# A change to a kernel

A Trainium2 kernel in Tile. Each change is traced through the code before it is run; then its result is given, and at the end why.

## The inputs

From the reference program:

~~~python
D_MODEL = 1024
BATCH = 1
SEQ = 256
DEPTH = 2
CTX_LEN = 256
GRID_W = 64
M_WIDTH = D_MODEL // 2
M_HEAD_DIM = 128
M_HEADS = M_WIDTH // M_HEAD_DIM
N_WIDTH = D_MODEL - M_WIDTH
N_HEAD_DIM = 64
N_HEADS = N_WIDTH // N_HEAD_DIM
MIX_WIDTH = M_WIDTH + N_WIDTH
G_COLS = 4 * M_HEADS
Q_COLS = 2 * M_WIDTH + N_WIDTH
KV_COLS = 2 * M_WIDTH + G_COLS + 2 * N_WIDTH
N_IN = Q_COLS + KV_COLS
CONV_WIDTH = 3
CHUNK = 128
WIN_H = 8
WIN_W = 16
ROPE_AXIS_DIM = M_HEAD_DIM // 2
ROPE_BASE = 10000.0
N_EXPERTS = 16
N_GROUPS = 4
EXPERTS_PER_GROUP = N_EXPERTS // N_GROUPS
TOP_K = 2
MOE_D_FF = 512
NORM_EPS = 1e-6
F_BIAS_LO = 3.0
F_BIAS_HI = 6.0
kernel_name = "hybrid_mlstm_natten_grouped_moe_dit"
_drawn_inputs = setup_inputs
def setup_inputs(seed: int = 0) -> dict:
    key = jax.random.key(seed)
    ks = jax.random.split(key, 24)
    f32 = jnp.float32
    def nrm(k, shape, s):
        return jax.random.normal(k, shape, f32) * s
    gate_base = jnp.concatenate([jnp.zeros((M_HEADS,), f32), jnp.linspace(F_BIAS_LO, F_BIAS_HI, M_HEADS),
                                 jnp.zeros((M_HEADS,), f32), jnp.linspace(F_BIAS_LO, F_BIAS_HI, M_HEADS)])
    return {
        "x": nrm(ks[0], (BATCH, SEQ, D_MODEL), 1.0),
        "c": nrm(ks[1], (BATCH, D_MODEL), 1.0),
        "ctx": nrm(ks[2], (BATCH, CTX_LEN, D_MODEL), 1.0),
        "c_ctx": nrm(ks[3], (D_MODEL,), 1.0),
        "ada_w": nrm(ks[4], (DEPTH, D_MODEL, 6 * D_MODEL), 0.5 * D_MODEL ** -0.5),
        "ada_b": nrm(ks[5], (DEPTH, 6 * D_MODEL), 0.02),
        "norm1_w": 1.0 + nrm(ks[6], (DEPTH, D_MODEL), 0.02),
        "w_in": nrm(ks[7], (DEPTH, D_MODEL, N_IN), D_MODEL ** -0.5),
        "conv_w": nrm(ks[8], (DEPTH, CONV_WIDTH, 2 * M_WIDTH), CONV_WIDTH ** -0.5),
        "conv_b": nrm(ks[9], (DEPTH, 2 * M_WIDTH), 0.02),
        "gate_b": gate_base[None, :] + nrm(ks[10], (DEPTH, G_COLS), 0.1),
        "mnorm_w": 1.0 + nrm(ks[11], (DEPTH, M_WIDTH), 0.02),
        "rpb": nrm(ks[12], (DEPTH, N_HEADS, 2 * WIN_H - 1, 2 * WIN_W - 1), 0.1),
        "w_out": nrm(ks[13], (DEPTH, MIX_WIDTH, D_MODEL), MIX_WIDTH ** -0.5),
        "norm2_w": 1.0 + nrm(ks[14], (DEPTH, D_MODEL), 0.02),
        "router_w": nrm(ks[15], (D_MODEL, N_EXPERTS), D_MODEL ** -0.5),
        "router_b": nrm(ks[16], (N_EXPERTS,), 0.01),
        "exp_w1": nrm(ks[17], (DEPTH, N_EXPERTS, D_MODEL, MOE_D_FF), D_MODEL ** -0.5),
        "exp_w3": nrm(ks[18], (DEPTH, N_EXPERTS, D_MODEL, MOE_D_FF), D_MODEL ** -0.5),
        "exp_w2": nrm(ks[19], (DEPTH, N_EXPERTS, MOE_D_FF, D_MODEL), MOE_D_FF ** -0.5),
        "final_norm_w": 1.0 + nrm(ks[20], (D_MODEL,), 0.02),
    }
def setup_inputs(seed=0):
    import zlib
    import numpy as np
    out = dict(_drawn_inputs(seed))
    spreads = {}
    factors = {'norm1_w': 8.0, 'conv_b': 44.52, 'mnorm_w': 5.593, 'rpb': 8.0, 'final_norm_w': 8.817}
    for name, (base, spread) in spreads.items():
        noise = np.random.default_rng([zlib.crc32(name.encode()), seed]).standard_normal(out[name].shape)
        drawn = base * np.exp(spread * noise) if base else spread * noise
        out[name] = jnp.asarray(drawn.astype(out[name].dtype))
    for name, factor in factors.items():
        out[name] = (out[name] * factor).astype(out[name].dtype)
    return out
~~~

## The kernel

This version passes the check below. Parts that the changes do not touch are left out, as marked.

~~~python
import itertools
from contextlib import ExitStack
import numpy as np
import concourse.bass as bass
import concourse.tile as tile
from concourse import mybir
from concourse.bass import ds
F32 = mybir.dt.float32
F32R = mybir.dt.float32r
BF = mybir.dt.bfloat16
I32 = mybir.dt.int32
AF = mybir.ActivationFunctionType
# ... lines 13 to 17 left out
D = 1024
KT = D // P
# ... lines 20 to 24 left out
NE = 16
# ... lines 26 to 31 left out
B = 64
# ... lines 33 to 40 left out
def weave(main, fill, per):
    due = 0.0
    for i, _ in enumerate(main):
        due += per(i) if callable(per) else per
        while due >= 1:
            due -= 1
            if next(fill, None) is None:
# ... lines 48 to 64 left out
class Stream:
# ... lines 66 to 72 left out
    def next(self, ahead=None):
        ahead = self.ahead if ahead is None else ahead
# ... lines 75 to 82 left out
class Kernel:
# ... lines 84 to 88 left out
    def constants(self):
        nc, p, a = self.nc, self.pers, self.a
        cc = self.work.tile([P, 2, KT], F32, name="ccol")
        nc.sync.dma_start(cc, a["c_cols"])
        self.svec = p.tile([P, KT, 62], F32, name="svec")
# ... lines 94 to 97 left out
        self.ident = p.tile([P, P], F32, name="ident")
        nc.vector.tensor_scalar(self.ident, jp, 0.0, None, op0=ALU.is_equal)
# ... lines 100 to 120 left out
        slots = self.work.tile([P, 512], F32, name="slots_f", tag="t2", bufs=T2)[:, :P]
        nc.gpsimd.iota(slots, pattern=[[1, P]], base=0, channel_multiplier=0,
                       allow_small_or_imprecise_dtypes=True)
        self.slots = p.tile([P, P], F32, name="slots")
# ... lines 125 to 131 left out
    def router_constants(self):
        nc, p, a = self.nc, self.pers, self.a
        self.rw = p.tile([P, KT, 32], F32, name="rw")
# ... lines 135 to 147 left out
        t = pool.tile([P, 4, 512], F32, name="raw").rearrange("p a b -> p (a b)")
        (queue or self.nc.sync).dma_start(t, src)
        return t.rearrange("p (k n) -> p k n", n=n)
    def split(self, raw, k, n=2):
        pool = self.hilos[self.nhilo % len(self.hilos)]
        self.nhilo += 1
        hi = pool.tile([P, 2, 512], F32R, name="whi")
        lo = pool.tile([P, 2, 512], F32R, name="wlo")
# ... lines 156 to 158 left out
    def ps(self, dt=F32):
        return self.psum.tile([P, 512], dt, name="ps")
# ... lines 161 to 172 left out
    def ada_chunk(self, acc, raws, i, first, last):
        parts = [raw[:, k] for raw in raws for k in range(raw.shape[1])]
        for k in range(KT):
            q = k % 4
            self.nc.tensor.matmul(acc[q * 32:(q + 1) * 32], self.svec[:, k, 30 - 2 * i:62 - 2 * i], parts[k],
                                  start=first and k < 4, stop=last and k >= 4,
                                  tile_position=(0, 32 * q), skip_group_check=True)
    def ada_norm1(self, l, out, raws):
        nc = self.nc
        n1 = self.work.tile([P, KT], F32, name="n1w")
# ... lines 183 to 186 left out
        S = self.pers.tile([P, KT, 2], F32, name=f"n1S{l}")
        A = self.pers.tile([P, KT, 2], F32, name=f"n1A{l}")
        out[l] = (A, S)
        for half in range(2):
            b = self.ada_bias(l, half, 2, 2) if half else b
            for c0 in (0,) if l or half else (0, 256):
# ... lines 193 to 203 left out
                for j in range(m):
                    nc.tensor.matmul(acc[:, 4 * j:4 * j + 4], part[:, j * P:(j + 1) * P], self.selrow[:, 0:4],
                                     start=True, stop=True, skip_group_check=True)
# ... lines 207 to 209 left out
                nc.vector.scalar_tensor_tensor(A[:, k:k + m], p3[:, :, 1], 1.0, bcast(n1[:, k:k + m, None], [P, m, 2]),
# ... lines 211 to 222 left out
        ps = acc
# ... lines 224 to 228 left out
        ps = self.ps()
# ... lines 230 to 254 left out
    def norm1_T(self, r_, use, rows=None):
# ... lines 256 to 258 left out
        for i in range(2):
            r = rows[i] if rows else self.rstd_row(g0 + i)
# ... lines 261 to 263 left out
        for k in range(0, KT, 2):
            pt = self.ps()
            p3 = pt.rearrange("p (j t) -> p j t", j=2)
            for jj in range(2):
                c = (k + jj) % 4 * P
                for i in range(2):
                    nc.tensor.transpose(p3[:, jj, i * P:(i + 1) * P], xs[i][(k + jj) // 4][:, c:c + P], self.ident)
            use(k, p3)
    def norm1_mod(self, l, k, r_, src):
        nc = self.nc
        A, S = self.ada_out[l]
        s = slice(0, 256) if r_ else slice(256, 512)
        hf = self.work.tile([P, 2, 256], F32, name="hf", tag="t2", bufs=T2)
        for jj in range(2):
            a, b = A[:, k + jj, r_:r_ + 1], S[:, k + jj, r_:r_ + 1]
# ... lines 279 to 285 left out
    def proj_T(self, st, tok, evac):
        nc = self.nc
        acc = None
        for k2 in range(4):
            hi, lo = st.next()
            acc = acc or [self.ps() for _ in range(4)]
            for kk in range(2):
                k = k2 * 2 + kk
                for i in range(4):
# ... lines 295 to 298 left out
                    nc.tensor.matmul(o, lo[:, kk, s], self.hh[:, k, tok], start=False, stop=k == KT - 1)
# ... lines 300 to 302 left out
    def proj_tok(self, st, tiles, evac):
        nc = self.nc
        acc = None
        for k2 in range(4):
            hi, lo = st.next()
            acc = acc or {g: self.ps() for g in tiles}
            for kk in range(2):
                k = k2 * 2 + kk
                for g in tiles:
# ... lines 312 to 314 left out
                    nc.tensor.matmul(acc[g], self.hh[:, k, s], lo[:, kk], start=False, stop=k == KT - 1)
# ... lines 316 to 319 left out
    def proj_gates(self, l, out):
        nc = self.nc
        v8 = lambda t: t.rearrange("p a b -> p (a b)")[:, :KT * P].rearrange("p (k m) -> p k m", k=KT)
        w = v8(self.raw.tile([P, 4, 512], F32, name="raw"))
        nc.sync.dma_start(w, self.a["w_gates"][l])
        yield True
        hi = v8(self.hilo.tile([P, 2, 512], F32R, name="whi"))
        lo = v8(self.hilo.tile([P, 2, 512], F32R, name="wlo"))
        nc.scalar.copy(hi, w)
        nc.vector.tensor_tensor(lo, w, hi.bitcast(F32), op=ALU.subtract)
        ps = self.ps()
        out.append(ps)
        for k in range(KT):
            nc.tensor.matmul(ps, hi[:, k], self.hh[:, k], start=k == 0, stop=False)
            nc.tensor.matmul(ps, hi[:, k], self.hl[:, k], start=False, stop=False)
            nc.tensor.matmul(ps, lo[:, k], self.hh[:, k], start=False, stop=k == KT - 1)
            if k == 3:
                yield True
    def conv(self, l, accs, dst, ctx, k_side):
        nc, w = self.nc, self.work
        g0 = 0 if ctx else 1
        Y = []
        for i, ps in enumerate(accs):
# ... lines 343 to 369 left out
    def gates(self, l, got):
        nc, w, m = self.nc, self.work, self.mix
        ps = got[0]
        gb = w.tile([64, 2], F32, name="gb")
        nc.gpsimd.dma_start(gb, self.a["gate_cols"][l])
        I = w.tile([P, 512], F32, name="gI", tag="t2", bufs=T2)[:64]
# ... lines 376 to 385 left out
        I, Fr = I[:R], Fr[:R]
# ... lines 387 to 403 left out
        mm = m.tile([R, 8], F32, name="gm")
        nc.vector.memset(mm, 0.0)
        for c in range(4):
            s = slice(c * P, (c + 1) * P)
            nc.vector.tensor_tensor_scan(M[:, s], a[:, s], a[:, s], mm[:, c:c + 1], op0=ALU.max, op1=ALU.max)
            e = c * P + P - 1
            nc.vector.tensor_tensor(mm[:, c + 1:c + 2], M[:, e:e + 1], b[:, e:e + 1], op=ALU.add)
# ... lines 411 to 418 left out
        nc.vector.tensor_tensor(wf.rearrange("p (c t) -> p c t", c=4), bcast(mm[:, 0:4, None], [R, 4, P]),
# ... lines 420 to 423 left out
        at = w.tile([P, 512], F32, name="gat", tag="t2", bufs=T2)[:64]
# ... lines 425 to 432 left out
        yield "rows"
        pe = self.ps()
        for g in range(4):
            nc.tensor.matmul(pe[:, g * 64:g * 64 + 64], en[:, g * P:(g + 1) * P], self.ident[:64, :64],
                             start=True, stop=True, skip_group_check=True)
            nc.tensor.matmul(pe[:, 256 + g * 64:320 + g * 64], at[:, g * P:(g + 1) * P], self.ident[:64, :64],
                             start=True, stop=True, skip_group_check=True)
# ... lines 440 to 450 left out
        self.G = NM, WI, enm, wold
    def mlstm_head(self, h, lat_only):
        nc, w = self.nc, self.work
        NM, WI, enm, wold = self.G
        rev = lambda ap: ap.rearrange("p (g t) -> p g t", g=2)[:, :, ::-1]
        tiles = (2, 3) if lat_only else (0, 1, 2, 3)
# ... lines 457 to 459 left out
        for d in range(2):
# ... lines 461 to 470 left out
            wt = w.tile([P, 4, 1], F32, name="wtok", bufs=4)
            e = P - 1 if d == 0 else 0
            nc.vector.tensor_copy(wt, dt[:, :, e:e + 1])
            WT.append(wt)
# ... lines 475 to 483 left out
        for g in range(4):
            s = slice(g * P, (g + 1) * P)
            if g in tiles:
                nc.tensor.matmul(pqk[:, s], self.kT[:, h, s], self.qT[:, h, s], start=True, stop=True,
                                 skip_group_check=True)
            nc.tensor.transpose(pk[:, s], self.kT[:, h, s], self.ident)
# ... lines 490 to 497 left out
        for d in range(2):
            dh = d * 4 + h
            pu = self.ps()
            for c in range(3):
                g = ORDER[d][c]
                nc.tensor.matmul(pu[:, c * 129:c * 129 + 129], KW[d][:, g], self.vt[:, g, h], start=True, stop=True,
                                 skip_group_check=True)
# ... lines 505 to 511 left out
        for d in range(2):
            for half in ((1,) if lat_only else (0, 1)):
                po = self.ps()
                for gi in range(2):
# ... lines 516 to 519 left out
                    nc.tensor.matmul(o, DT[d][:, g], self.vt[:, g, h], start=True, stop=not c, skip_group_check=True)
                    if c:
                        nc.tensor.matmul(o, WB[d][:, s], CS[d][:, c - 1], start=False, stop=True,
                                         skip_group_check=True)
# ... lines 524 to 539 left out
    def attention(self, l, tiles, done):
# ... lines 541 to 543 left out
        def scores(g, i):
# ... lines 545 to 548 left out
            if lat and i % 2 == 0:
                self.B = w.tile([P, 64, 4, 4], F32, name="rpbt", tag="t4", bufs=T4)
                src = self.a["rpb_rows"]
                for r2 in range(2):
                    r = (g - 2) * 2 + r2
                    off = src.offset + ((l * 4 + r) * 2 + i // 2) * 127 * 16
                    with self.tc.issue_after(self.powed.ins):
                        nc.gpsimd.dma_start(self.B[r2 * 64:(r2 + 1) * 64].rearrange("p a b c -> p (a b c)"),
# ... lines 557 to 562 left out
            for j in range(2):
                h, S = 2 * i + j, psS[j]
                if lat:
                    bias = self.mixn.tile([P, 4, 64], F32, name="nbias", bufs=2)
                    nc.gpsimd.tensor_tensor(bias, self.B[:, ::-1, :, h % 4].rearrange("p c r -> p r c"), self.winmask,
# ... lines 568 to 576 left out
        def turn(g, i, ps):
            nk = 4 if g >= 2 else 2
            n = nk * P
            out = []
            for j, p in enumerate(ps):
                pT = self.ps()
                for k in range(nk):
                    nc.tensor.transpose(pT[:, k * P:(k + 1) * P], p[:, k * P:(k + 1) * P], self.ident)
                t = self.att.tile([P, 512], F32, name="prT")
                (nc.vector.tensor_copy if j and i % 2 else nc.scalar.copy)(t[:, :n], pT[:, :n])
                out.append(t)
            return out
        def values(g, i, ts):
# ... lines 590 to 593 left out
            for k in range(nk):
                for j in range(2):
                    h, o = 2 * i + j, slice(64 * j, 64 * j + 64)
                    nc.tensor.matmul(pO[o, i * P:(i + 1) * P], self.nv[:, k, h * 64:(h + 1) * 64],
                                     ts[j][:, k * P:(k + 1) * P], start=k == 0, stop=k == nk - 1,
                                     tile_position=(0, 64 * j), skip_group_check=True)
            if i == 3:
# ... lines 601 to 603 left out
                for h in range(8):
                    o = 64 * (h % 2)
                    nc.tensor.matmul(pR[o:o + 64, h // 2 * P:h // 2 * P + P], bcast(rs[:, h:h + 1], [P, 64]), self.ident,
                                     start=True, stop=True, tile_position=(0, o), skip_group_check=True)
                done(g, pO, pR)
        ps, ts = {}, {}
        for u in range(len(units) + 2):
# ... lines 611 to 614 left out
            if 0 <= u - 1 < len(units):
                ts[u - 1] = turn(*units[u - 1], ps.pop(u - 1))
            yield True
    def transposed(self, src, dst_hi, dst_lo, s, full=None):
        nc = self.nc
        n = src.shape[1] // P
        for kg in range(0, n, 4):
            m = min(4, n - kg)
            pt = self.ps()
            for j in range(m):
                nc.tensor.transpose(pt[:, j * P:(j + 1) * P], src[:, (kg + j) * P:(kg + j + 1) * P], self.ident)
            p3 = pt[:, :m * P].rearrange("p (k t) -> p k t", k=m)
# ... lines 627 to 629 left out
    def mixer(self, l):
        nc, tc, a = self.nc, self.tc, self.a
        last = l == DEPTH - 1
        tiles = (2, 3) if last else (0, 1, 2, 3)
        tok = slice(256, 512) if last else slice(0, 512)
        mp = lambda n, side=None: tc.tile_pool(name=f"{n}{l}", bufs=1, side=side, reuse_waits="tile")
        with mp("mixA") as m:
            hh = m.tile([P, KT, 512], F32R, name="hh")
            hl = m.tile([P, KT, 512], F32R, name="hl")
# ... lines 639 to 649 left out
            with tc.tile_pool(name=f"rawF{l}", bufs=2, reuse_waits="tile") as rawF, \
# ... lines 651 to 653 left out
                with ExitStack() as held:
                    for i in (self.yread, *self.lat_done) if l else ():
                        held.enter_context(tc.issue_after(i.ins))
                    self.mixer_front(l, got, pg, st, tok)
            self.raws, self.hilos = [self.raw], [self.hilo]
            with mp("mixN") as mn:
# ... lines 660 to 696 left out
                def mo():
# ... lines 698 to 704 left out
                    mt.extend((m.tile([P, KT, 512], F32R, name="hh"), m.tile([P, KT, 512], F32R, name="hl")))
# ... lines 706 to 731 left out
    def mixer_front(self, l, got, pg, st, tok):
# ... lines 733 to 752 left out
        if l == 0:
# ... lines 754 to 757 left out
            def mod(*ks):
                for k in ks:
# ... lines 760 to 792 left out
        else:
# ... lines 794 to 798 left out
            with self.tc.issue_after(self.modded.ins):
# ... lines 800 to 805 left out
        rows = False
        for _ in q:
            rows = rows or next(gates) == "rows"
        for i, _ in enumerate(k):
            if i == 0:
                next(convs[0])
            for _ in range(l + 1):
                rows = rows or next(gates) == "rows"
        while not rows:
            rows = next(gates) == "rows"
# ... lines 816 to 828 left out
    def out_proj(self, l, tiles, mh, ml, pool):
        nc, w = self.nc, self.a["w_out"]
        st = Stream(self, [w[l, half, q] for half in range(2) for q in range(2)])
        def mm(acc, g, k2, part):
            hi, lo = part
            s = slice(g * P, (g + 1) * P)
            for kk in range(2):
# ... lines 836 to 838 left out
                nc.tensor.matmul(acc, mh[:, k, s], lo[:, kk], start=False, stop=k == KT - 1)
# ... lines 840 to 856 left out
        for k2 in range(4):
            part = st.next()
            acc = acc or {g: self.ps() for g in tiles}
            for g in tiles:
                mm(acc[g], g, k2, part)
# ... lines 862 to 873 left out
        for n, g in enumerate(tiles):
            acc = self.ps()
            for k2 in range(4):
                mm(acc, g, k2, parts[k2])
# ... lines 878 to 898 left out
        if not l:
            with self.tc.issue_after(self.scored.ins):
                self.route_slots(l, 0)
        if l:
            self.acc = [[self.ps() for _ in range(2)] for _ in tiles]
            with self.tc.issue_after(self.scored.ins):
                for i, t in enumerate(tiles):
                    for h in range(2):
                        nc.tensor.matmul(self.acc[i][h], self.ident, self.X[:, t, h * 512:(h + 1) * 512], start=True,
                                         stop=False, skip_group_check=True)
# ... lines 909 to 926 left out
    def norm2_cols(self, l, tiles):
# ... lines 928 to 942 left out
        n2 = m.tile([P, KT], F32, name="n2w")
# ... lines 944 to 947 left out
        for b in range(4):
            nc.tensor.matmul(cols[:, b * 16:b * 16 + 16], self.mods[:, b * P:(b + 1) * P], self.modselr, start=True,
                             stop=True, skip_group_check=True)
        c3 = cols[:, :64].rearrange("p (b i) -> p b i", b=4)
        A = m.tile([P, KT, 2], F32, name="A2c")
        S = m.tile([P, KT, 2], F32, name="S2c")
        for half in range(2):
# ... lines 955 to 957 left out
            nc.vector.scalar_tensor_tensor(A[:, k], c3[:, :, 8 + i:10 + i], 1.0, bcast(n2[:, k, None], [P, 4, 2]),
                                           op0=ALU.add, op1=ALU.mult)
        self.rwA = {}
        for r in kinds:
            self.rwA[r] = m.tile([P, KT, 32], F32, name=f"rwA{r}")
            nc.vector.tensor_tensor(self.rwA[r], self.rw, bcast(A[:, :, r:r + 1], [P, KT, 32]), op=ALU.mult)
        for k in range(KT):
            q = k % 4
            nc.tensor.matmul(cols[32 * q:32 * q + 32, 64:66], self.rw[:, k], S[:, k], start=k < 4, stop=k >= 4,
                             tile_position=(0, 32 * q), skip_group_check=True)
        part = m.tile([P, 2], F32, name="rwS")
        nc.vector.tensor_copy(part, cols[:, 64:66])
        for r in range(2):
            nc.tensor.matmul(cols[:, 128 + r * NE:128 + (r + 1) * NE], bcast(part[:, r:r + 1], [P, P]),
                             self.selrow[:, :NE], start=True, stop=True, skip_group_check=True)
# ... lines 973 to 981 left out
    def norm2_turn(self, g, kg):
        nc = self.nc
        pt = self.ps()
        for j in range(4):
            k = kg * 4 + j
            nc.tensor.transpose(pt[:, j * P:(j + 1) * P], self.X[:, g, k * P:(k + 1) * P], self.ident)
        hT = self.work.tile([P, 4, P], F32, name="h2T", tag="t2", bufs=T2)
        self.turned = (nc.scalar.copy if kg else nc.vector.tensor_copy)(hT, pt.rearrange("p (k t) -> p k t", k=4))
        self.h2T[g, kg] = hT
    def norm2_logits(self, l, g, kg):
# ... lines 992 to 996 left out
        for q in range(4):
            nc.tensor.matmul(pl[32 * q:32 * q + 32, :P], self.rwA[r][:, kg * 4 + q], self.h2T[g, kg][:, q], start=kg == 0,
                             stop=kg == 1, tile_position=(0, 32 * q), skip_group_check=True)
# ... lines 1000 to 1005 left out
        self.scored = nc.tensor.matmul(pl[:, P:P + NE], part, self.selrow[:, :NE], start=True, stop=True,
                                       skip_group_check=True)
# ... lines 1008 to 1031 left out
    def norm2_parts(self, g):
        with self.tc.issue_after(self.chosen.ins) if g == 3 else ExitStack():
# ... lines 1034 to 1049 left out
    def load_rows(self, u):
# ... lines 1051 to 1055 left out
        rows = []
        for i, n in enumerate(("whi", "wlo")):
            t = pool.tile([P, 2, 512], F32, name=n)
            self.nc.sync.dma_start(t.rearrange("p k n -> p (k n)"), u[:, i * 1024:(i + 1) * 1024])
            rows += [t[:, 0], t[:, 1]]
        return rows
    def prefetch(self, n, queue=None):
        while len(self.loaded) < n:
            u = next(self.units, None)
            if u is None:
                break
            self.loaded.append(self.load_rows(u) if self.whole else self.load(u, queue))
    def take(self, n):
        self.prefetch(n)
        u, self.loaded = self.loaded[:n], self.loaded[n:]
        return u
    def moe(self, l):
        nc, tc, a = self.nc, self.tc, self.a
        tiles = (2, 3) if l else (0, 1, 2, 3)
        nt = len(tiles)
        with tc.tile_pool(name=f"moe{l}", bufs=1, reuse_waits="tile") as m, \
                tc.tile_pool(name=f"moe2{l}", bufs=2, reuse_waits="tile") as m2, \
                tc.tile_pool(name=f"raw{l}", bufs=RAW2[l], reuse_waits="tile") as raw2, \
                ExitStack() as rest:
# ... lines 1080 to 1084 left out
            else:
                hilo2 = rest.enter_context(tc.tile_pool(name=f"hilo{l}", bufs=HILO2, reuse_waits="tile"))
# ... lines 1087 to 1090 left out
            with tc.issue_after(self.scored.ins):
# ... lines 1092 to 1103 left out
            else:
                self.experts(l, nt, R, self.hd, self.yd, mod5)
                self.raws = [self.raw]
                with tc.issue_after(self.yread.ins):
# ... lines 1108 to 1123 left out
    def route_tiles(self, l, i):
# ... lines 1125 to 1166 left out
        G = nc.gpsimd
        both, wt = t("both", [2, NE]), t("wt", [2])
        with self.tc.issue_after(self.chosen.ins):
            for j in each:
                G.tensor_tensor(both[:, j], O[:, i + j], bcast(sc[:, j, None, :], [P, 2, NE]), op=ALU.mult)
                nc.scalar.activation(R["gw"][:, i + j], both[:, j], AF.Copy, accum_out=wt[:, j, 0:1])
            V.reciprocal(wt[:, :, 1], wt[:, :, 0])
            for j in each:
                nc.scalar.mul(R["gw"][:, i + j], both[:, j], wt[:, j, 1:2])
                if l:
                    G.tensor_tensor(R["gate"][:, i + j], R["gw"][:, i + j, 0], R["gw"][:, i + j, 1], op=ALU.add)
# ... lines 1178 to 1189 left out
            V.tensor_reduce(R["slot"][:, w], both, axis=AX.X, op=ALU.add)
            for j in range(n):
                self.slotted(i + j)
    def earlier(self, i, pp):
        nc, R = self.nc, self.R
        for j in range(i + 1):
            nc.tensor.matmul(pp, self.tri if j == i else self.onesb, R["ind"][:, j], start=j == 0,
                             stop=j == i, skip_group_check=True)
# ... lines 1198 to 1204 left out
    def dispatch(self, tag=""):
# ... lines 1206 to 1209 left out
        for i, c in each:
            self.routed_mm = nc.tensor.matmul(pd[:, 0:2 * NE], R["oh"][:, i, c],
                                              R["val"][:, i, c].rearrange("p f e -> p (f e)"), start=(i, c) == each[0],
                                              stop=(i, c) == each[-1], skip_group_check=True)
# ... lines 1214 to 1220 left out
        for i, c in each:
            nc.tensor.matmul(pw[:, 0:NE], R["oh"][:, i, c].bitcast(F32), R["gw"][:, i, c], start=(i, c) == each[0],
                             stop=(i, c) == each[-1], skip_group_check=True)
# ... lines 1224 to 1243 left out
    def expert_in(self, x, acc):
        nc = self.nc
        acc.extend((self.ps(), self.ps()))
        for h in range(2):
            w13 = self.take(2)
            for q in range(2):
                for i, ps in enumerate(acc):
                    hi, lo = self.split(w13[i], q * 2)
                    for kk in range(2):
# ... lines 1253 to 1256 left out
                        nc.tensor.matmul(ps, xh, lo[:, kk], start=False, stop=k == KT - 1)
# ... lines 1258 to 1270 left out
    def expert_out(self, aT, py, start, stop):
        nc = self.nc
        ah, al = aT
        w2 = self.take(2)
        for half in range(2):
            for k2 in range(2):
                hi, lo = self.split(w2[half], k2 * 2)
                for kk in range(2):
                    k = k2 * 2 + kk
                    nc.tensor.matmul(py[half], ah[:, k], hi[:, kk], start=start and k == 0, stop=False)
                    nc.tensor.matmul(py[half], al[:, k], hi[:, kk], start=False, stop=False)
                    nc.tensor.matmul(py[half], ah[:, k], lo[:, kk], start=False, stop=stop and k == 3)
                self.aside()
    def aside(self):
        if self.side and next(self.side[0], None) is None:
            self.side.pop(0)
    def pipeline(self, x_of, gate_of, done, per, between=None):
# ... lines 1288 to 1294 left out
        for e in range(NE):
            if e + 1 < NE:
                begin(e + 1)
            aT = self.expert_act(accs[e], gate_of(e), 1 if e + 1 < NE else 2)
            if between and e + 1 == NE:
                between()
            if e % per == 0:
                py = [self.ps(), self.ps()]
            self.expert_out(aT, py, e % per == 0, e % per == per - 1)
            if e + 1 < NE:
                run(gens[e + 1])
            if e % per == per - 1:
                done(e, py)
    def experts(self, l, nt, R, hd, yd, mod5):
# ... lines 1309 to 1312 left out
        for x in XG:
            nc.scalar.mul(x.rearrange("p (k s) -> p k s", k=KT), bcast(self.slots[:, None, :], [P, KT, P]), 0.0)
# ... lines 1315 to 1318 left out
        held = self.routed, self.turned
        self.count()
        with tc.issue_after(self.routed_mm.ins), tc.issue_after(self.routed.ins):
# ... lines 1322 to 1332 left out
        def done(e, py):
            if e == NE - 1:
                return combine(py)
            if e == NE - 2:
                return first(py)
            y = self.work.tile([P, D], F32, name="y", tag="t4", bufs=T4)
            for half in range(2):
                nc.scalar.copy(y[:, half * 512:(half + 1) * 512], py[half])
            sc = self.scatter(yd, idx[:, 1, e:e + 1], ntok, y)
            for o in scats:
                self.tc.declare_no_dep(sc.ins, o.ins, reason="other rows")
            scats.append(sc)
            if e == NE - 3:
                self.prefetch(6)
                with tc.issue_after(sc.ins):
# ... lines 1348 to 1353 left out
        def first(py):
            kept.append(modulated(py, XG[(NE + 1) % 3], XG[NE % 3]))
            for g in (2, 3):
                read(g)
                for s in halves:
                    y = Y[g][:, 0, s]
                    nc.gpsimd.tensor_tensor(y, y, Y[g][:, 1, s], op=ALU.add)
                    nc.vector.tensor_tensor(y, y, self.mb5[0][:, s], op=ALU.mult)
                    nc.vector.tensor_tensor(self.X[:, g, s], self.X[:, g, s], y, op=ALU.add)
            for g in (0, 1):
                read(g)
                for s in halves:
                    y = Y[g][:, 0, s]
                    nc.gpsimd.tensor_tensor(y, y, Y[g][:, 1, s], op=ALU.add)
        def modulated(py, t, y):
            for half, s in enumerate(halves):
                nc.vector.tensor_tensor(t[:, s], py[half], self.mb5[0][:, s], op=ALU.mult)
                nc.scalar.copy(y[:, s], py[half])
            return t, y
        def rows(ps, j, src, g, s):
            nc.tensor.matmul(ps, oht[:, g, j], src[:, s], start=j == 0, stop=j == 1)
            return ps
        def between():
            for g in (2, 3):
                for s in halves:
                    lat[g, s.start] = rows(self.ps(), 0, kept[0][0], g, s)
        def read(g):
            Y[g] = self.rawB.tile([P, 4, 512], F32, name="raw").rearrange("p (c h) n -> p c (h n)", c=2)
            self.yread = nc.sync.dma_start(Y[g], yd.rearrange("(c i p) d -> i p c d", c=2, p=P)[g])
        def combine(py):
            t, y = modulated(py, *(self.work.tile([P, D], F32, name=n, tag="t4", bufs=T4) for n in ("ylat", "y")))
            for g in (2, 3):
                for s in halves:
                    nc.vector.tensor_tensor(self.X[:, g, s], self.X[:, g, s], rows(lat[g, s.start], 1, t, g, s), op=ALU.add)
            self.lat_rows = [self.rstd_row(g) for g in (2, 3)]
            self.lat_done = self.squared, self.summed, self.powed
            with ExitStack() as behind:
                for i in self.lat_done:
                    behind.enter_context(tc.issue_after(i.ins))
                for g in (0, 1):
                    for s in halves:
                        z = Y[g][:, 0, s]
                        ps = rows(rows(self.ps(), 0, kept[0][1], g, s), 1, y, g, s)
                        nc.vector.tensor_tensor(z, z, ps, op=ALU.add)
                        nc.gpsimd.tensor_tensor(z, z, self.mb5[1][:, s], op=ALU.mult)
                        nc.gpsimd.tensor_tensor(self.X[:, g, s], self.X[:, g, s], z, op=ALU.add)
        with tc.issue_after(held[0].ins), tc.issue_after(held[1].ins):
            self.pipeline(x_of, lambda e: d[:, 1, e:e + 1], done, 1, between)
    def experts_blocks(self, l, nt, R, mod5):
        nc, tc, m, m2 = self.nc, self.tc, self.m, self.m2
        V, X = nc.vector, self.X
        halves = [slice(0, 512), slice(512, 1024)]
        G, W, A, Y = {}, {}, {}, {}
        slots1 = m.tile([P, 2, B], F32, name="slots1")
        V.tensor_scalar(slots1, self.slots.rearrange("p (b s) -> p b s", b=2), 1.0, None, op0=ALU.add)
        def gather(ps, n, k, oh, b, es):
            i = 0
            for src in (self.h2h, self.h2l):
                for j in range(nt):
                    nc.tensor.matmul(ps[:, n], src[:, j, k * P:(k + 1) * P],
                                     oh[:, j, b, es].rearrange("p e s -> p (e s)"), start=i == 0,
                                     stop=i == 2 * nt - 1, skip_group_check=True)
                    i += 1
        def group(g):
            oh = m2.tile([P, nt, 2, 4, B], F32R, name="goh")
            og = m2.tile([P, nt, 4, B], F32, name="gog")
            for b in range(2):
                for i in range(nt):
                    V.tensor_tensor(oh[:, i, b], bcast(slots1[:, b, None, :], [P, 4, B]),
                                    bcast(R["sg"][:, i, 4 * g:4 * g + 4, None], [P, 4, B]), op=ALU.is_equal)
            yield True
            xT = m2.tile([P, KT, 4, B], F32, name="xT")
            for k in range(0, KT, 2):
                ps = self.ps()
                for kk in range(2):
                    gather(ps, slice(kk * 256, kk * 256 + 256), k + kk, oh, 0, slice(0, 4))
                (nc.scalar.copy if k % 4 else V.tensor_copy)(xT[:, k:k + 2],
                                                             ps.rearrange("p (k e s) -> p k e s", k=2, e=4))
                yield True
            for i in range(nt):
                nc.gpsimd.tensor_tensor(og[:, i], oh[:, i, 1].bitcast(F32),
                                        bcast(R["gate"][:, i, 4 * g:4 * g + 4, None], [P, 4, B]), op=ALU.mult)
            two = lambda i, pr: oh[:, i, 0, 2 * pr:2 * pr + 2].rearrange("p e s -> p (e s)").bitcast(F32)
            ps = self.ps()
            for pr in range(2):
                for i in range(nt):
                    nc.tensor.matmul(ps[:, 4 * pr:4 * pr + 4], two(i, pr), R["gate"][:, i, 4 * g:4 * g + 4],
                                     start=i == 0, stop=i == nt - 1, skip_group_check=True)
            gate = m2.tile([P, 2, 4], F32, name="ggate")
            V.tensor_copy(gate, ps[:, 0:8].rearrange("p (r e) -> p r e", r=2))
            ps = self.ps()
            oht = m2.tile([P, 2, nt, P], F32R, name="goht")
            for pr in range(2):
                for i in range(nt):
                    j = pr * nt + i
                    nc.tensor.transpose(ps[:, j * P:(j + 1) * P], two(i, pr), self.ident)
            nc.scalar.copy(oht, ps.rearrange("p (r i t) -> p r i t", r=2, i=nt))
            G[g] = oh, og, xT, oht, gate
# ... lines 1452 to 1462 stand in the diff
            nc.scalar.activation(s[a], ps[b], AF.Silu)
            if gate is None:
                V.tensor_tensor(s[a], ps[a], s[a], op=ALU.mult)
            else:
                V.scalar_tensor_tensor(s[a], ps[a], gate[a], s[a], op0=ALU.mult, op1=ALU.mult)
            return s[a], self.ident[a, a]
        def turn(s, ident):
            pt = self.ps()
            for j in range(4):
                nc.tensor.transpose(pt[:, j * B:(j + 1) * B], s[:, j * P:(j + 1) * P], ident)
            aT = m2.tile([P, 4, B], F32, name="aT")
            nc.scalar.copy(aT, pt[:, :4 * B].rearrange("p (k s) -> p k s", k=4))
            return aT
        def outer(aT, w):
            py = self.ps()
            for k in range(4):
                pair(py, k, aT[:, k], w[4][k], w[5][k], 4)
            return py
        def rows(y, py):
            for c, s in zip((0, B), halves):
                V.tensor_tensor(y[:, s], py[c:c + B], self.mb5[0][c:c + B, s], op=ALU.mult)
        def extra(e):
            g, j = divmod(e, 4)
            oh, og = G[g][:2]
            ps = self.ps()
            for k in range(KT):
                gather(ps, slice(k * B, (k + 1) * B), k, oh, 1, slice(j, j + 1))
            x = self.work.tile([P, KT, B], F32, name="ex", tag="t2", bufs=T2)
            nc.scalar.copy(x, ps.rearrange("p (k s) -> p k s", k=KT))
            ps = self.ps()
            inner(lambda k: x[:, k], W[e], range(KT), ps)
            aT = turn(*act(ps))
            ps = self.ps()
            for i in range(nt):
                nc.tensor.transpose(ps[:B, i * P:(i + 1) * P], og[:, i, j], self.ident)
            oht = self.work.tile([P, 512], F32, name="eoht", tag="t2", bufs=T2)[:B, :nt * P]
            nc.scalar.copy(oht, ps[:B, :nt * P])
            y = self.work.tile([P, D], F32, name="y", tag="t4", bufs=T4)[:B]
            rows(y, outer(aT, W[e]))
            for i in range(nt):
                for h, s in enumerate(halves):
                    nc.tensor.matmul(acc[i][h], oht[:, i * P:(i + 1) * P], y[:, s], start=False, stop=False,
                                     skip_group_check=True)
        def combine(n, last=False):
            oht = G[n // 2][3][:, n % 2]
            for i in range(nt):
                for h, s in enumerate(halves):
                    if last:
                        nc.tensor.matmul(acc[i][h], oht[:, i].bitcast(F32), Y[n][:, s], start=False, stop=True,
                                         skip_group_check=True)
                    else:
                        for part in Y[n]:
                            nc.tensor.matmul(acc[i][h], oht[:, i], part[:, s], start=False, stop=False,
                                             skip_group_check=True)
        def parts(n):
            t = Y[n]
            yh = self.work.tile([P, D], F32R, name="gyh", tag="t4", bufs=T4)
            yl = self.work.tile([P, D], F32R, name="gyl", tag="t4", bufs=T4)
            nc.scalar.copy(yh, t)
            V.tensor_tensor(yl, t, yh.bitcast(F32), op=ALU.subtract)
            Y[n] = yh, yl
        def final(i, x):
            ss = self.work.tile([P, 4], F32, name="n2q", bufs=4)
            o = [self.work.tile([P, 512], F32, name="fin", tag="t2", bufs=T2) for _ in range(2)]
            for h, s in enumerate(halves):
                junk = self.work.tile([P, 512], F32, name="junk2", tag="t2", bufs=T2)
                nc.scalar.activation(junk, x[h], AF.Square, accum_out=ss[:, h:h + 1])
                V.tensor_tensor(o[h], x[h], X[:, 1, s], op=ALU.mult)
            V.tensor_scalar(ss[:, 2:3], ss[:, 0:1], 1.0 / D, EPS, op0=ALU.mult, op1=ALU.add)
            V.scalar_tensor_tensor(ss[:, 2:3], ss[:, 1:2], 1.0 / D, ss[:, 2:3], op0=ALU.mult, op1=ALU.add)
            nc.gpsimd.tensor_tensor(ss[:, 3:4], ss[:, 2:3], self.mhalf[:, 0:1], op=ALU.pow)
            nc.scalar.mul(o[0], o[0], ss[:, 3:4])
            V.tensor_scalar(o[1], o[1], ss[:, 3:4], None, op0=ALU.mult)
# ... lines 1536 to 1548 stand in the diff
        value = lambda e: nc.values_load(R["cnt"][0:1, 1 + e:2 + e], engines=(ET.PE, ET.Activation, ET.DVE), min_val=0,
                                         max_val=nt * P)
        v = value(0)
# ... lines 1552 to 1557 stand in the diff
            if e + 1 < NE:
                v = value(e + 1)
            if e % 4 == 0 and e + 4 < NE:
                self.side.append(group(e // 4 + 1))
# ... lines 1562 to 1571 stand in the diff
            py = outer(aT, W.pop(e))
            rows(Y[n][odd * B:odd * B + B], py)
            if odd and e + 1 < NE:
                parts(n)
            self.prefetch(len(self.raws) - 6)
            self.aside()
            if e + 1 < NE:
                first(e + 1, range(4, KT))
            self.aside()
        combine(n, True)
        for i in range(nt):
            final(i, acc[i])
        for i in range(nt):
            for h, s in enumerate(halves):
                (V.tensor_copy if h else nc.scalar.copy)(X[:, 2 + i, s], acc[i][h])
        v = nc.values_load(R["cnt"][0:1, 0:1], min_val=0, max_val=nt * P)
        with tc.If(v > P):
            self.overflow_rows(l, nt, R)
            for i in range(nt):
                final(i, [X[:, 2 + i, s] for s in halves])
    def add_mod5(self, y, g, half):
        nc = self.nc
        s = slice(half * 512, (half + 1) * 512)
        t = self.work.tile([P, 512], F32, name="y5", tag="t2", bufs=T2)
        nc.vector.tensor_tensor(t, y, self.mb5[int(g < 2)][:, s], op=ALU.mult)
        nc.vector.tensor_tensor(self.X[:, g, s], self.X[:, g, s], t, op=ALU.add)
    def overflow_expert(self, l, e, src, idx, ntok, gate):
        nc, m, m2, a = self.nc, self.m, self.m2, self.a
        xg = self.work.tile([P, D], F32, name="oxg", tag="t4", bufs=T4)
        nc.gpsimd.memset(xg, 0.0)
        self.gather(src, idx, ntok, xg)
        xT = self.work.tile([P, KT, P], F32, name="oxT", tag="t4", bufs=T4)
        for kg in range(2):
            pt = self.ps()
            for j in range(4):
                k = kg * 4 + j
                nc.tensor.transpose(pt[:, j * P:(j + 1) * P], xg[:, k * P:(k + 1) * P], self.ident)
            nc.vector.tensor_copy(xT[:, kg * 4:kg * 4 + 4], pt.rearrange("p (k t) -> p k t", k=4))
        hps = []
        unit = lambda u, k: a["exp_w"][l, ds(e, 1), u, :, k * 512:(k + 1) * 512].rearrange("o p f -> (o p) f")
        for n in range(2):
            ps = self.ps()
            for k in range(KT):
                wt = self.work.tile([P, 512], F32, name="ow", tag="t2", bufs=T2)
                nc.sync.dma_start(wt, unit(2 * (k // 4) + n, k % 4))
                nc.tensor.matmul(ps, xT[:, k], wt, start=k == 0, stop=k == KT - 1)
            hps.append(ps)
        s = self.work.tile([P, FF], F32, name="os", tag="t2", bufs=T2)
        nc.scalar.activation(s, hps[0], AF.Silu)
        nc.vector.scalar_tensor_tensor(s, hps[1], gate, s, op0=ALU.mult, op1=ALU.mult)
        pt = self.ps()
        for j in range(4):
            nc.tensor.transpose(pt[:, j * P:(j + 1) * P], s[:, j * P:(j + 1) * P], self.ident)
        aT = self.work.tile([P, 4, P], F32, name="oaT", tag="t2", bufs=T2)
        nc.vector.tensor_copy(aT, pt.rearrange("p (k t) -> p k t", k=4))
        y = self.work.tile([P, D], F32, name="oy", tag="t4", bufs=T4)
        for half in range(2):
            ps = self.ps()
            for k in range(4):
                wt = self.work.tile([P, 512], F32, name="ow", tag="t2", bufs=T2)
                nc.sync.dma_start(wt, unit(4 + half, k))
                nc.tensor.matmul(ps, aT[:, k], wt, start=k == 0, stop=k == 3)
            nc.scalar.copy(y[:, half * 512:(half + 1) * 512], ps)
        return y
    def overflow(self, l, nt, R, hd, yd):
        nc, tc, m = self.nc, self.tc, self.m
        ntok = nt * P
        v = nc.values_load(R["cnt"][0:1, 0:1], min_val=0, max_val=ntok)
        with tc.If(v > P):
            for rnd in range(1, nt):
                for i in range(nt):
                    self.slotted(i, rnd)
                idx, d = self.dispatch("o")
                f = m.tile([P, NE, 3], F32, name="of")
                nc.vector.tensor_copy(f[:, :, 0:2], idx.rearrange("p f e -> p e f"))
                nc.vector.tensor_copy(f[:, :, 2], d[:, 1])
                tab = self.dram.tile([NE, P, 3], F32, name="otab")
                nc.sync.dma_start(tab.rearrange("e p f -> p e f"), f)
                with tc.For_i(0, NE) as e:
                    c = m.tile([P, 3], F32, name="oc")
# ... lines 1652 to 1665 left out
        slot = m.tile([P, nt, 2], F32, name="g_slot")
# ... lines 1667 to 1713 left out
                tc.tile_pool(name="raw", bufs=RAW) as self.raw, \
                tc.tile_pool(name="hilo", bufs=2) as self.hilo, \
                tc.tile_pool(name="work", bufs=2) as self.work, \
                tc.tile_pool(name="psum", bufs=8, space=PSUM) as self.psum, \
# ... lines 1718 to 1814 left out
~~~

## The check

Each version is built for the chip and then run in the instruction-level simulator with its race detector on. The run must end, and the outputs must be finite and agree with the reference within bounds. A version can fail by a data race, a semaphore race, a deadlock, NaN or inf, wrong values, a read of memory that it has not written, or a refusal by the build. The simulator fills memory that was never written with NaN and refuses most reads of bytes that still belong to an earlier tile. Tile gives a tile its slot at its first write; tiles of one tag take their slots in the order in which the code first writes them, while other ready work may be reordered; a deadlock over slots is found when the kernel is built. The race detector takes semaphore waits and drains, with what follows from them, as order. Queue order serves between TensorE's matmuls and transposes, except in the row-tile case below; on another engine it does not order a compute instruction's write after an earlier compute instruction's read, whatever the distance. It also counts as data races, when nothing orders them, two engines on one PSUM bank and 32-partition quadrant, reads included; two matmuls from different row tiles of one tiling mode into one bank and quadrant; and two Pool instructions in which different Q7 cores both read or both write the same 16 partitions, the cores being counted from each operand's start partition. A wait on an engine's compute instruction covers its earlier compute instructions. Most reads of SBUF or PSUM bytes last written under another tensor's name are refused, padding included.

## Change 1, to the kernel above

~~~diff
--- before.py
+++ after.py
@@ -1452,11 +1452,13 @@
             yield True
         def pair(o, k, x, wa, wb, n):
             for c, wt in ((0, wa), (B, wb)):
-                nc.tensor.matmul(o[c:c + B], x, wt, start=k == 0, stop=k == n - 1, tile_position=(0, c),
-                                 skip_group_check=True)
+                mm = nc.tensor.matmul(o[c:c + B], x, wt, start=k == 0, stop=k == n - 1, tile_position=(0, c),
+                                      skip_group_check=True)
+            return mm
         def inner(x, w, ks, ps, odd=0):
             for k in ks:
-                pair(ps, k, x(k), w[2 * (k // 4) + 1 - odd][k % 4], w[2 * (k // 4) + odd][k % 4], KT)
+                mm = pair(ps, k, x(k), w[2 * (k // 4) + 1 - odd][k % 4], w[2 * (k // 4) + odd][k % 4], KT)
+            return mm
         def act(ps, odd=0, gate=None):
             a, b = slice(odd * B, odd * B + B), slice(B - odd * B, 2 * B - odd * B)
             s = self.work.tile([P, 512], F32, name="s1", tag="t2", bufs=T2)
@@ -1536,13 +1538,14 @@
             for h, s in enumerate(halves):
                 nc.sync.dma_start(self.out[i * P:(i + 1) * P, s], o[h])
         def first(e, ks):
-            if e not in A:
-                W[e], A[e] = self.take(6), self.ps()
+            if e not in W:
+                W[e] = self.take(6)
             g, j = divmod(e, 4)
-            inner(lambda k: G[g][2][:, k, j], W[e], ks, A[e], e % 2)
+            return inner(lambda k: G[g][2][:, k, j], W[e], ks, A[e], e % 2)
         acc = self.acc
         self.count()
         run(group(0))
+        A[0] = self.ps()
         first(0, range(KT))
         mod5()
         nc.gpsimd.dma_start(X[:, 1], self.row_bcast("final_norm_w", 0, D))
@@ -1552,6 +1555,10 @@
         for e in range(NE):
             n, odd = divmod(e, 2)
             turned = act(A.pop(e), odd, G[e // 4][4][:, n % 2, e % 4:e % 4 + 1])
+            if e + 1 < NE:
+                A[e + 1] = self.ps()
+                nc.tensor.matmul(A[e + 1][:, 0:B], self.ident, self.ident[:, 0:B], start=True, stop=True,
+                                 skip_group_check=True)
             with tc.If(v > B):
                 extra(e)
             self.prefetch(len(self.raws) - 2)
@@ -1562,10 +1569,13 @@
             if e + 1 < NE:
                 while (e + 1) // 4 not in G:
                     self.aside()
-                first(e + 1, range(0, 4))
-            aT = turn(*turned)
-            if not odd and e:
-                combine(n - 1)
+                begun = first(e + 1, range(0, 4))
+            with ExitStack() as behind:
+                if e + 1 < NE:
+                    behind.enter_context(tc.issue_after(begun.ins))
+                aT = turn(*turned)
+                if not odd and e:
+                    combine(n - 1)
             self.aside()
             if not odd:
                 Y[n] = self.work.tile([P, D], F32, name="yp", tag="t4", bufs=T4)
~~~

### Trace

1. The diff, hunk by hunk.
- Hunk 1: `pair` and `inner` return their last matmul as `mm`. Operands unchanged.
- Hunk 2: `first` no longer allocates `A[e]`, tests `e not in W`, and returns `inner(...)`. `A[0] = self.ps()` stands before `first(0, range(KT))`. Tag "ps", pool `psum`, `bufs=8`.
- Hunk 3: after `act`, `A[e + 1] = self.ps()` and a new matmul into `A[e + 1][:, 0:B]` from `self.ident` and `self.ident[:, 0:B]`, placed before `tc.If(v > B)`.
- Hunk 4: `turn` and `combine(n - 1)` go under `tc.issue_after(begun.ins)` when `e + 1 < NE`.

2. Hunk 1. `first` is called with `range(KT)`, `range(0, 4)` and `range(4, KT)`, and `extra` with `range(KT)`, so each loop runs and `mm` is bound. `outer` and `extra` drop the value. The emitted instructions are the same.

3. Hunk 2, the key test. Does `e not in W` take weights twice or not at all?
- `first(0, range(KT))`: W is empty, so `take(6)` runs.
- Trip 0: `first(1, range(0, 4))` takes six; `W.pop(0)`; `first(1, range(4, KT))` finds `W[1]`.
- Trip 7: the same with `W[8]`; `W.pop(7)` removes another key.
- Trip 15: no call to `first`; `extra(15)` and `outer` use `W[15]`, taken in trip 14.
There are 16 takes, at the old points. `A[e + 1]` is set in hunk 3 before either call and popped at the top of trip e + 1.

4. Legality of the new matmul. `self.ident` is an SBUF tile [128, 128] F32. As lhsT it gives K = 128 and M = 128; rhs is [128, 64]; the output is [128, 64] fp32, 256 bytes at the start of one bank, from partition 0. `self.ident` is written in `constants` by `tensor_scalar(self.ident, jp, ...)`, long before this read. N = 64 is under 512.

5. Does the dummy result leak into the sum? It has `start=True`, so it clears the bits of the bank on all four quadrants, writes columns 0 to 63 with the identity's first 64 columns, and sets those bits. Then `pair` at k = 0 issues `matmul(o[0:64], ..., start=True)` and `matmul(o[64:128], ..., start=True)`, each 512 columns wide. The Trainium skill, page "PSUM — Partial Sum Buffer", states that a first matmul clears the bits of the whole bank on the quadrants it writes and overwrites. The first covers quadrants 0 and 1, the second 2 and 3, so all 128 × 64 dummy values are replaced. Steps k = 1 to 7 accumulate, `stop` at k = 7. Between the dummy and k = 0, `extra(e)` starts groups only in tiles of its own, and two live tiles do not share a bank.

6. Order of the dummy against `pair` at k = 0. Both are TensorE writes to one bank. All use rows from 0 with K = 128; `tile_position=(0, c)` moves the column only, so no two row tiles meet. The Trainium skill, page "TensorE: Matmul & The Clock Gate", states that matmuls start and end in program order, and queue order serves the race detector here. The `If` block also lies between them. The dummy is the tile's first write, so it takes the slot and the release of the previous holder gates it; on trip 0 it cannot take the bank of `A[0]` before the `Silu` and the `scalar_tensor_tensor` in `act` have read it.

7. PSUM slots at the `If`. The suspicion: does one more live tile starve `extra`? With l = 1, nt = 2, and `self.acc` holds 2 × 2 = 4 banks from `out_proj` until `final`. `A[e]` is last read in `act`, before the block. `A[e + 1]` is now live across it: 5 held, 3 free. `extra(e)` allocates five tiles in a chain:
- gather `ps`, released after `nc.scalar.copy(x, ...)`;
- `inner` `ps`, released after `act`;
- `pt`, released after the copy to `aT`;
- transpose `ps`, released after the copy to `oht`;
- `py`, released after `rows`.
Each release depends only on earlier code, so even one free bank lets the chain advance, and three remain.

8. Does a side generator hold a bank across the block? In `group`, each `yield True` after the first follows the copy out of its `ps`: `xT[:, k:k + 2]`, then `gate` and `oht` before the last yield. `py` of trip e − 1 is read by `rows` within that trip. The count of 5 stands for trips 0 to 14; on trip 15 no dummy is issued and the count is 4. The bodies of `count` and `mod5` are left out; they run before the loop.

9. Slots outside the `If`, trip 4 as a middle case. Live: 4 accumulators and `A[5]`. In code order follow `pt`, a `group(2)` tile from `aside`, `py`, another `group` tile. Each is drained by ScalarE or VectorE code written right after it. `A[5]` was also live over this stretch from `first(5, range(0, 4))` on. First-write order of the tag is A[5], tiles of `extra`, `pt`, and so on; none waits on the release of `A[5]`, which comes in trip 5, since three banks rotate.

10. Hunk 4. Can the new edges close a cycle? `begun` is the k = 3, c = 64 matmul of `first(e + 1, range(0, 4))`. The block adds no-sync edges from the TensorE instructions of `turn` and `combine` to it, in the direction of code order. `begun` needs the dummy, `xT` of `G[(e + 1) // 4]`, traced earlier, and `W[e + 1]`.

11. Do the loads of `W[e + 1]` wait on slots that only later work frees? `take(6)` stands where it stood. A load waits on a "raw" or a "whi"/"wlo" slot; if that slot belonged to `w[4]` or `w[5]` of expert e, it would be freed only by `outer`, which follows `turn`, which now follows `begun`. But `begun` reads only `w[0]` and `w[1]` (k // 4 = 0). `self.prefetch(len(self.raws) - 2)` after the `If` loads all but two units' worth of pools, the two kept back matching the two units of `W[e]` still unread, `w[4]` and `w[5]`. `prefetch(len(self.raws) - 6)` after `outer` keeps back the six of `W[e + 1]`. By this count units 0 and 1 of e + 1 land in slots already released. The pool rotation in `load_rows` and the length of `self.raws` are left out.

12. `combine(n - 1)` reads `Y[n - 1]`, made by `parts` in trip e − 1, and `oht` of `G[(n - 1) // 2]`; `begun` writes neither. Trip 0 skips it, trip 2 runs `combine(0)`, trip 14 `combine(6)`. On trip 15 the stale `begun` is not used, as `if e + 1 < NE` is false. All writes to `acc[i][h]` in `combine` and `extra` stay `start=False` on TensorE in queue order.

13. Weighing. No fault follows from the printed lines. The riskiest new access is the dummy write into `A[e + 1][:, 0:B]` held across the `If`; it is closed by `start=k == 0` in `pair` for values and by the count of 5 of 8 banks for slots. The remaining doubt is a slot deadlock through the weight pools, whose rotation is not printed. The forecast is a pass.

Verdict before the run: it passes the check (chance of passing: 83 in 100).

### Result

The version deadlocked.

~~~text
DeadlockException: Deadlock detected!
Tile raw_9506 (needed by I-9507, InstDMACopy from kernel.py::149) is waiting for a slot of tag 'raw' (without tag= or offset=, a tile's tag is its name) of pool 'rawB1' (bufs=4); all of that tag's slots are held by raw_9283, raw_9285, raw_9287, raw_9289.
Tile raw_9559 (needed by I-9560, InstDMACopy from kernel.py::149) is waiting for a slot of tag 'raw' (without tag= or offset=, a tile's tag is its name) of pool 'raw' (bufs=3); all of that tag's slots are held by raw_9291, raw_9293, raw_9295.
Tile whi_9687 (needed by I-9688, InstDMACopy from kernel.py::1059) is waiting for a slot of tag 'whi' (without tag= or offset=, a tile's tag is its name) of pool 'hilo' (bufs=2); all of that tag's slots are held by whi_9301, whi_9305.
Tile wlo_9689 (needed by I-9690, InstDMACopy from kernel.py::1059) is waiting for a slot of tag 'wlo' (without tag= or offset=, a tile's tag is its name) of pool 'hilo' (bufs=2); all of that tag's slots are held by wlo_9303, wlo_9307.
Tile raw_9683 (needed by I-9684, InstDMACopy from kernel.py::149) is waiting for a slot of tag 'raw' (without tag= or offset=, a tile's tag is its name) of pool 'raw1' (bufs=2); all of that tag's slots are held by raw_9297, raw_9299.
Tile goh_10226 (needed by I-10228, InstTensorTensor from kernel.py::1422) is waiting for a slot of tag 'goh' (without tag= or offset=, a tile's tag is its name) of pool 'moe21' (bufs=2); all of that tag's slots are held by goh_9318, goh_9541.
Tile ps_9423 (needed by I-9422, BassTileConditionalBlock from kernel.py::1562) is waiting for a slot of tag 'ps' (without tag= or offset=, a tile's tag is its name) of pool 'psum' (bufs=8); only 5 of that tag's slots are held (by ps_9211, ps_9212, ps_9213, ps_9214, ps_9420), but this control-flow block can't start until as many are free as its body uses.
If the tiles on a line above must be live at the same time, raise bufs= for their tag or give some of them another tag.
[cut]
~~~

## Trying a fix

The deciding line is the `ps` one: 5 slots of 8 are held, and the conditional block at line 1562, `with tc.If(v > B)`, cannot start on 3. `ps_9211` to `ps_9214` are the four accumulators, likely from `out_proj`; `ps_9420` is `A[1]`, first written by the dummy matmul that change 1 put before the block. `A[1]` is released only after the next trip's `act`, behind this block. The passing kernel held 4 there, so the block can start on 4 free slots but not on 3. The `raw`, `whi`, `wlo` and `goh` lines likely wait on work behind the block; the message is cut. With `extra` unchanged, a repair must leave four slots free at the `If`. Claiming `A[e + 1]` directly after it does so and keeps the early claim, the dummy and the new order.

~~~diff
--- before.py
+++ after.py
@@ -1556,10 +1556,10 @@
             n, odd = divmod(e, 2)
             turned = act(A.pop(e), odd, G[e // 4][4][:, n % 2, e % 4:e % 4 + 1])
+            with tc.If(v > B):
+                extra(e)
             if e + 1 < NE:
                 A[e + 1] = self.ps()
                 nc.tensor.matmul(A[e + 1][:, 0:B], self.ident, self.ident[:, 0:B], start=True, stop=True,
                                  skip_group_check=True)
-            with tc.If(v > B):
-                extra(e)
             self.prefetch(len(self.raws) - 2)
             if e + 1 < NE:
~~~

At each `If` only the four accumulators stay held, as in the passing kernel, since `A[e]` is released after `act`. After it, `A[e + 1]` makes five and three slots rotate. The first fault may have hidden a cycle through `issue_after`, but `begun` reads only units 0 and 1 of `W[e + 1]`, while `outer` frees units 4 and 5 of `W[e]`: 9 loaded plus 2 unread make the 11 weight slots. A pass is likely. Chance of passing: 88 in 100.

The patched version passed the check.

The pass confirms that the block starts once `A[e + 1]` is claimed behind it; the patched version was not run on a chip. The patch cures the fault for the check and keeps the `issue_after` order. Against "keeps the early claim": the claim and the dummy are no longer ahead of the `If`, and that part of the change is given up. The try's weight count rests partly on left-out lines: 11 is the sum of the `bufs` in the message, and how `self.raws` is built and how `load_rows` rotates the pools are not printed. Another place to mend may be `extra`, if its body can be made to use no more than three slots.

## Why change 1 failed

The rule that decides the case comes from the tool message: a control-flow block cannot start until as many slots of a tag are free as its body uses, so slots freed inside the body do not count towards its start. In the kernel before the change, `act` had released `A[e]` before the block, and `first` allocated `A[e + 1]` only behind it. Four slots were free there, which was enough.

On a chip. The build stops while the instructions are being ordered, so no program exists and nothing reaches a chip.

The trace in hindsight. Step 7 counted correctly, "5 held, 3 free" and five tiles in `extra(e)`, then closed with "even one free bank lets the chain advance, and three remain". It assumed that the slots of a `tc.If` body are granted one by one, as in unrolled code, and never asked what the block needs before it starts.

The printed code showed the lost margin: 4 free slots at the block in the passing kernel, 3 after the dummy write, against five `self.ps()` calls along the body. The step rested on unchecked builder behaviour and should have stayed open as the leading risk.

Step 9's "none waits on the release of `A[5]`" is false for the same reason: its list includes the tiles of `extra`, and their block waits for the slot that `A[5]` holds. Its order is also wrong in one place: `group(2)` is appended in trip 4, and its first step stops at the `yield True` before any `self.ps()`, so no `group(2)` tile of this tag stands between `pt` and `py`. Step 13 called the slots closed "by the count of 5 of 8 banks" and put the remaining doubt on the weight pools. The patched version passed with the weight loads untouched.

To carry over. When a change moves a tile's first write ahead of a `tc.If`, count the slots of that tag still free at the block's entry and compare them with what the body uses of that tag, which can be fewer than its calls: four free slots served five calls in the earlier kernel. The block needs its slots free before it starts, so where it needs more than one, a release chain inside the body does not make one free slot enough.
